# Moving the softmax-denominator round trip and several stores of the two attention loops to other DMA queues, with per-sequence lead fractions

A Trainium2 kernel in Tile, reviewed for correctness before it was run.

## The reference

~~~python
import jax, jax.numpy as jnp
from jax import lax
import numpy as np
D_MODEL = 1024
BATCH = 1
SEQ = 512
DEPTH = 1
DEC_BATCH = 1
DEC_SEQ = 1024
PAST_LEN = 128
GRID_W = 64
HEAD_DIM = 64
A_HEADS = 8
A_KV_HEADS = 2
A_GROUP = A_HEADS // A_KV_HEADS
B_HEADS = 8
NA_ROWS_MAX = 8
NA_COLS = 16
Q_BLOCK = 128
D_FF = 4 * D_MODEL
ROPE_THETA = 10000.0
ALPHA = (2 * DEPTH) ** 0.25
BETA = (8 * DEPTH) ** -0.25
EPS = 1e-6
A_Q = A_HEADS * HEAD_DIM
A_KV = A_KV_HEADS * HEAD_DIM
B_W = B_HEADS * HEAD_DIM
N_IN = A_Q + 2 * A_KV + 3 * B_W + 2 * D_MODEL
SPLIT_POINTS = [A_Q, A_Q + A_KV, A_Q + 2 * A_KV, A_Q + 2 * A_KV + B_W,
                A_Q + 2 * A_KV + 2 * B_W, A_Q + 2 * A_KV + 3 * B_W,
                A_Q + 2 * A_KV + 3 * B_W + D_MODEL]
RPB_R = 2 * NA_ROWS_MAX - 1
RPB_C = 2 * NA_COLS - 1
kernel_name = "hybrid_gqa_natten_deepnorm_encoder"
def _layer_norm(x):
    xf = x.astype(jnp.float32)
    mu = jnp.mean(xf, -1, keepdims=True)
    var = jnp.mean(jnp.square(xf - mu), -1, keepdims=True)
    return ((xf - mu) * lax.rsqrt(var + EPS)).astype(x.dtype)
def _layer_norm_affine(x, g, b):
    xf = x.astype(jnp.float32)
    mu = jnp.mean(xf, -1, keepdims=True)
    var = jnp.mean(jnp.square(xf - mu), -1, keepdims=True)
    y = (xf - mu) * lax.rsqrt(var + EPS) * g.astype(jnp.float32) + b.astype(jnp.float32)
    return y.astype(x.dtype)
def _rms_norm(x, g):
    xf = x.astype(jnp.float32)
    y = xf * lax.rsqrt(jnp.mean(jnp.square(xf), -1, keepdims=True) + EPS) * g.astype(jnp.float32)
    return y.astype(x.dtype)
def _axial_rope_tables(n_tok):
    t = np.arange(n_tok)
    n_pairs_axis = HEAD_DIM // 4
    inv_freq = 1.0 / (ROPE_THETA ** (np.arange(n_pairs_axis) * 2.0 / (HEAD_DIM // 2)))
    ang = np.concatenate([(t // GRID_W)[:, None] * inv_freq[None, :],
                          (t % GRID_W)[:, None] * inv_freq[None, :]], -1)
    return jnp.asarray(np.cos(ang), jnp.float32), jnp.asarray(np.sin(ang), jnp.float32)
def _apply_rope(x, cos, sin):
    xf = x.astype(jnp.float32).reshape(x.shape[:-1] + (HEAD_DIM // 2, 2))
    x0, x1 = xf[..., 0], xf[..., 1]
    c = cos[None, :, None, :]
    s = sin[None, :, None, :]
    out = jnp.stack([x0 * c - x1 * s, x0 * s + x1 * c], -1).reshape(x.shape)
    return out.astype(x.dtype)
def _gqa_attention(q, k, v):
    bn, s_len = q.shape[0], q.shape[1]
    nblk = s_len // Q_BLOCK
    qb = q.reshape(bn, nblk, Q_BLOCK, A_KV_HEADS, A_GROUP, HEAD_DIM).transpose(1, 0, 2, 3, 4, 5)
    scale = HEAD_DIM ** -0.5
    def one_block(qi):
        s = jnp.einsum('bqkgd,bskd->bkgqs', qi, k).astype(jnp.float32) * scale
        p = jax.nn.softmax(s, axis=-1).astype(v.dtype)
        return jnp.einsum('bkgqs,bskd->bqkgd', p, v)
    o = lax.map(one_block, qb)
    return o.transpose(1, 0, 2, 3, 4, 5).reshape(bn, s_len, A_Q)
def _neighbourhood_tables(n_tok):
    rows = n_tok // GRID_W
    kr = min(NA_ROWS_MAX, rows)
    t = np.arange(n_tok)
    r, c = t // GRID_W, t % GRID_W
    rs = np.clip(r - kr // 2, 0, rows - kr)
    cs = np.clip(c - NA_COLS // 2, 0, GRID_W - NA_COLS)
    kr_idx = rs[:, None] + np.arange(kr)[None, :]
    kc_idx = cs[:, None] + np.arange(NA_COLS)[None, :]
    key_idx = (kr_idx[:, :, None] * GRID_W + kc_idx[:, None, :]).reshape(n_tok, -1)
    dr = kr_idx - r[:, None] + (NA_ROWS_MAX - 1)
    dc = kc_idx - c[:, None] + (NA_COLS - 1)
    bias_idx = (dr[:, :, None] * RPB_C + dc[:, None, :]).reshape(n_tok, -1)
    return key_idx.astype(np.int32), bias_idx.astype(np.int32)
def _neighbourhood_attention(q, k, v, rpb):
    bn, s_len = q.shape[0], q.shape[1]
    key_idx, bias_idx = _neighbourhood_tables(s_len)
    nblk = s_len // GRID_W
    n_win = key_idx.shape[1]
    qb = q.reshape(bn, nblk, GRID_W, B_HEADS, HEAD_DIM).transpose(1, 0, 2, 3, 4)
    kidx = jnp.asarray(key_idx.reshape(nblk, GRID_W, n_win))
    bias = rpb.reshape(B_HEADS, -1)[:, jnp.asarray(bias_idx)].astype(jnp.float32)
    bias = bias.reshape(B_HEADS, nblk, GRID_W, n_win).transpose(1, 0, 2, 3)
    scale = HEAD_DIM ** -0.5
    def one_block(args):
        qi, ki, bi = args
        kg = k[:, ki]
        vg = v[:, ki]
        s = jnp.einsum('bqhd,bqwhd->bhqw', qi, kg).astype(jnp.float32) * scale + bi[None]
        p = jax.nn.softmax(s, axis=-1).astype(v.dtype)
        return jnp.einsum('bhqw,bqwhd->bqhd', p, vg)
    o = lax.map(one_block, (qb, kidx, bias))
    return o.transpose(1, 0, 2, 3, 4).reshape(bn, s_len, B_W)
def _encoder_layer(x, c, cos, sin, w_ada, b_ada, w_in, q_norm_a, k_norm_a, rpb_b,
                   w_out_a, w_out_b, w_out, ln_mix_g, ln_mix_b,
                   w_ff1, w_ff2, ln_ff_g, ln_ff_b):
    bn, s_len, _ = x.shape
    mod = jnp.dot(jax.nn.silu(c), w_ada) + b_ada
    sh1, sc1, g1, sh2, sc2, g2 = jnp.split(mod[:, None, :], 6, axis=-1)
    u = _layer_norm(x) * (1.0 + sc1) + sh1
    proj = jnp.dot(u, w_in)
    qa, ka, va, qb, kb, vb, ga, gb = jnp.split(proj, SPLIT_POINTS, axis=-1)
    qa = _apply_rope(_rms_norm(qa.reshape(bn, s_len, A_HEADS, HEAD_DIM), q_norm_a), cos, sin)
    ka = _apply_rope(_rms_norm(ka.reshape(bn, s_len, A_KV_HEADS, HEAD_DIM), k_norm_a), cos, sin)
    va = va.reshape(bn, s_len, A_KV_HEADS, HEAD_DIM)
    oa = jnp.dot(_gqa_attention(qa, ka, va), w_out_a)
    ob = jnp.dot(_neighbourhood_attention(
        qb.reshape(bn, s_len, B_HEADS, HEAD_DIM),
        kb.reshape(bn, s_len, B_HEADS, HEAD_DIM),
        vb.reshape(bn, s_len, B_HEADS, HEAD_DIM), rpb_b), w_out_b)
    mixed = jnp.dot(jax.nn.sigmoid(ga) * oa + jax.nn.sigmoid(gb) * ob, w_out)
    x = _layer_norm_affine(ALPHA * x + (1.0 + g1) * mixed, ln_mix_g, ln_mix_b)
    u = _layer_norm(x) * (1.0 + sc2) + sh2
    h = jnp.dot(jnp.square(jax.nn.relu(jnp.dot(u, w_ff1))), w_ff2)
    x = _layer_norm_affine(ALPHA * x + (1.0 + g2) * h, ln_ff_g, ln_ff_b)
    return x
def setup_inputs(seed: int = 0) -> dict:
    key = jax.random.key(seed)
    ks = jax.random.split(key, 20)
    f32 = jnp.float32
    nrm = lambda k, shape, s: jax.random.normal(k, shape, f32) * s
    return {
        "x_prompt": nrm(ks[0], (BATCH, SEQ, D_MODEL), 1.0),
        "x_sample": nrm(ks[1], (DEC_BATCH, DEC_SEQ, D_MODEL), 1.0),
        "c_prompt": nrm(ks[2], (BATCH, D_MODEL), 1.0),
        "c_sample": nrm(ks[3], (DEC_BATCH, D_MODEL), 1.0),
        "w_ada": nrm(ks[4], (DEPTH, D_MODEL, 6 * D_MODEL), 0.5 * D_MODEL ** -0.5),
        "b_ada": nrm(ks[5], (DEPTH, 6 * D_MODEL), 0.02),
        "w_in": nrm(ks[6], (DEPTH, D_MODEL, N_IN), D_MODEL ** -0.5),
        "q_norm_a": 1.0 + nrm(ks[7], (DEPTH, HEAD_DIM), 0.05),
        "k_norm_a": 1.0 + nrm(ks[8], (DEPTH, HEAD_DIM), 0.05),
        "rpb_b": nrm(ks[9], (DEPTH, B_HEADS, RPB_R, RPB_C), 0.1),
        "w_out_a": nrm(ks[10], (DEPTH, A_Q, D_MODEL), A_Q ** -0.5),
        "w_out_b": nrm(ks[11], (DEPTH, B_W, D_MODEL), B_W ** -0.5),
        "w_out": nrm(ks[12], (DEPTH, D_MODEL, D_MODEL), BETA * D_MODEL ** -0.5),
        "ln_mix_g": 1.0 + nrm(ks[13], (DEPTH, D_MODEL), 0.05),
        "ln_mix_b": nrm(ks[14], (DEPTH, D_MODEL), 0.02),
        "w_ff1": nrm(ks[15], (DEPTH, D_MODEL, D_FF), D_MODEL ** -0.5),
        "w_ff2": nrm(ks[16], (DEPTH, D_FF, D_MODEL), BETA * D_FF ** -0.5),
        "ln_ff_g": 1.0 + nrm(ks[17], (DEPTH, D_MODEL), 0.05),
        "ln_ff_b": nrm(ks[18], (DEPTH, D_MODEL), 0.02),
    }
def reference(x_prompt, x_sample, c_prompt, c_sample, w_ada, b_ada, w_in, q_norm_a, k_norm_a,
              rpb_b, w_out_a, w_out_b, w_out, ln_mix_g, ln_mix_b, w_ff1, w_ff2, ln_ff_g, ln_ff_b):
    cos_p, sin_p = _axial_rope_tables(x_prompt.shape[1])
    cos_s, sin_s = _axial_rope_tables(x_sample.shape[1])
    y_prompt = x_prompt
    y_sample = x_sample
    for l in range(DEPTH):
        layer_params = (w_ada[l], b_ada[l], w_in[l], q_norm_a[l], k_norm_a[l], rpb_b[l],
                        w_out_a[l], w_out_b[l], w_out[l], ln_mix_g[l], ln_mix_b[l],
                        w_ff1[l], w_ff2[l], ln_ff_g[l], ln_ff_b[l])
        y_prompt = _encoder_layer(y_prompt, c_prompt, cos_p, sin_p, *layer_params)
        y_sample = _encoder_layer(y_sample, c_sample, cos_s, sin_s, *layer_params)
    return (y_prompt, y_sample)
_drawn_inputs = setup_inputs
def setup_inputs(seed=0):
    import zlib
    import numpy as np
    out = dict(_drawn_inputs(seed))
    spreads = {}
    factors = {'q_norm_a': 8.0, 'k_norm_a': 8.0, 'rpb_b': 8.0, 'ln_mix_b': 2.807, 'ln_ff_b': 2.909}
    for name, (base, spread) in spreads.items():
        noise = np.random.default_rng([zlib.crc32(name.encode()), seed]).standard_normal(out[name].shape)
        drawn = base * np.exp(spread * noise) if base else spread * noise
        out[name] = __import__('jax').numpy.asarray(drawn.astype(out[name].dtype))
    for name, factor in factors.items():
        out[name] = (out[name] * factor).astype(out[name].dtype)
    return out
~~~

## The kernel before

This version passed the check below.

Parts that the change does not touch are left out, as marked.

~~~python
from contextlib import ExitStack
from functools import partial
import numpy as np
import concourse.bass as bass
import concourse.tile as tile
from concourse import mybir
from concourse.masks import make_identity
from concourse._compat import with_exitstack
F32 = mybir.dt.float32
F32R = mybir.dt.float32r
BF16 = mybir.dt.bfloat16
AF = mybir.ActivationFunctionType
ALU = mybir.AluOpType
AX = mybir.AxisListType
P = 128
D = 1024
KT = D // P
CH = 512
TT = CH // P
GW = 64
HD = 64
FF = 4096
ALPHA = 2.0 ** 0.25
EPS = 1e-6
KC0 = (0, 8, 24, 32)
RPB_W = 1009
NM = 26
MK = 3
LN = 0.35
AHEAD = 1
GQ = (0.55, 0.58)
AT = (1.02, 0.96)
LEAD = 0.05
NLEAD = 0.11
GAP = 8
HP = 1000
NEG = -1e30
class Kern:
# ... lines 39 to 62 left out
    def primed(g):
        first = next(g)
        def rest():
            yield first
            yield from g
        return rest()
# ... lines 69 to 75 left out
    def pool(self, name, side="left", bufs=1, **kw):
        st = ExitStack()
        p = st.enter_context(self.tc.tile_pool(name=name, bufs=bufs, side=side, reuse_waits="tile", **kw))
        return p, st
    def wunit(self, src, pool=None, tag="", bufs=4, gain=None, raws=None, engine=None):
        nc = self.nc
        if raws:
            raw = raws.tile([P, D], F32, tag="raw", name="raw", bufs=6)
        else:
            raw = self.W.tile([P, D], F32, tag="wraw", name="wraw", bufs=3)
        nc.sync.dma_start(raw, src)
        if gain is not None:
            nc.gpsimd.tensor_tensor(raw, raw, gain, op=ALU.mult)
        hi = (pool or self.W).tile([P, D], F32R, tag="whi" + tag, name="whi", bufs=bufs)
        lo = (pool or self.W).tile([P, D], F32R, tag="wlo" + tag, name="wlo", bufs=bufs)
# ... lines 91 to 93 left out
    def stream(self, srcs, ahead=AHEAD, **kw):
        srcs, units = list(srcs), []
        for i in range(len(srcs)):
            while len(units) < min(i + 1 + ahead, len(srcs)):
                units.append(self.wunit(srcs[len(units)], **kw))
            yield units[i]
    def load_twice(self, dst, src):
# ... lines 101 to 107 left out
    def mm3s(self, out, l, r, start, stop):
        mm = self.nc.tensor.matmul
        for i, (x, y) in enumerate(((l[0], r[0]), (l[0], r[1]), (l[1], r[0]))):
            mm(out, x, y, start=start and i == 0, stop=stop and i == 2)
            if self.small:
                self.small.pop(0)()
            yield
    def drain(self):
        while self.small:
            self.small.pop(0)()
    def dps(self):
        self.nd += 1
        return self.psD[self.nd % len(self.psD)].tile([P, CH], F32, tag="D", name="D")
# ... lines 121 to 123 left out
    def rstd_steps(self, pool, out, var, scale, n):
        nc = self.nc
        ve = pool.tile([P, n], F32, tag="rs_v", name="rs_v", bufs=4)
        t = pool.tile([P, n], F32, tag="rs_t", name="rs_t", bufs=4)
        nc.vector.tensor_scalar(ve, var, scale, EPS, op0=ALU.mult, op1=ALU.add)
        nc.gpsimd.tensor_tensor(out, ve, self.mhalf[:, :n], op=ALU.pow)
        yield
        self.tc.keep_in_program_order(nc.vector.tensor_tensor(t, out, out, op=ALU.mult))
# ... lines 132 to 134 left out
    def ln_row(self, pool, mv, xt):
        nc = self.nc
        st = pool.tile([P, 2, 6], F32, tag="bn_st", name="bn_st", bufs=4)
# ... lines 138 to 140 left out
    def ln_steps(self, pool, xts, tag, out, n=TT):
        mv = pool.tile([P, n, 2], F32, tag="mv" + tag, name="mv", bufs=2)
        rs = pool.tile([P, n], F32, tag="rs" + tag, name="rs", bufs=2)
# ... lines 144 to 149 left out
    def ln_stats(self, pool, xts, tag):
        out = []
        for _ in self.ln_steps(pool, xts, tag, out, len(xts)):
            pass
        return out
# ... lines 155 to 158 left out
    def mod_steps(self, pool, xns, s, sh0, sc0, kt, vector=False):
# ... lines 160 to 165 left out
        u = pool.tile([P, CH], F32, tag="uf", name="uf", bufs=3)
# ... lines 167 to 172 left out
    def setup(self):
# ... lines 174 to 176 left out
        C = self.C
        self.W, W_st = self.pool("wts")
        self.ctx.enter_context(W_st)
        self.dr = self.ctx.enter_context(tc.tile_pool(name="dr", bufs=1, space=bass.MemoryType.DRAM))
        self.ident = C.tile([P, P], F32, name="ident")
        make_identity(nc, self.ident)
        self.mhalf = C.tile([P, 40], F32, name="mhalf")
        nc.vector.memset(self.mhalf, -0.5)
        self.modc = C.tile([P, 2, 48], F32, name="modc")
        self.bcol = C.tile([P, 48], F32, name="bcol")
    def mod_pool(self):
        self.cpool, self.csb_st = self.pool("csb")
        self.csb = self.cpool.tile([P, 2, D], F32, name="csb")
    def mod_first(self, pool, xns, upool, U):
        nc, a = self.nc, self.a
        ct = pool.tile([P, KT, 2], F32, name="ct")
        sg = pool.tile([P, KT, 2], F32, name="sg")
        cs = pool.tile([P, KT, 4], F32R, name="cs")
# ... lines 195 to 200 left out
        nc.vector.tensor_scalar(self.bcol[:, 8:16], self.bcol[:, 8:16], 1.0, None, op0=ALU.add)
        pairs = lambda x: x.rearrange("p s (j n) -> p s j n", n=KT)
        unit = lambda i: self.wunit(a["wada_k"][i], raws=pool, engine=nc.gpsimd if i % 2 else nc.vector)
        def sums(b):
            ps = self.dps()
            for h in range(2):
                for i, w in enumerate(unit(2 * b + h)):
                    for k in range(4):
                        nc.tensor.matmul(ps[0:4, 0:256], cs[:, h * 4 + k, :], w[:, k * 256:(k + 1) * 256],
                                         start=h == 0 and i == 0 and k == 0, stop=h == 1 and i == 1 and k == 3)
            return ps
        ahead = sums(0)
        yield
        for b in range(KT):
# ... lines 215 to 217 left out
            row = pool.tile([4, 256], F32, tag="mrow", name="mrow", bufs=2)
# ... lines 219 to 229 left out
        for s in range(2):
            cb = pool.tile([P, D], F32, tag="cb", name="cb", bufs=1)
            nc.sync.dma_start(self.csb[:, s], a["c"][s].partition_broadcast(P))
            nc.scalar.activation(cb, self.csb[:, s], AF.Sigmoid)
            nc.vector.tensor_tensor(self.csb[:, s], self.csb[:, s], cb, op=ALU.mult)
    def mod_column(self, nt, w, pool):
        for s in range(2):
            junk = pool.tile([P, D], BF16, tag="junk", name="junk", bufs=1)
            self.nc.vector.tensor_tensor_reduce(junk, w, self.csb[:, s, :], 1.0, 0.0, ALU.mult, ALU.add,
                                                accum_out=self.modc[:, s, nt:nt + 1])
    def mod_rest(self, n0, n1):
        for nt in range(n0, n1):
            w = self.W.tile([P, D], F32, tag="wraw", name="wraw", bufs=3)
# ... lines 243 to 245 left out
    def mod_finish(self, pool):
# ... lines 247 to 253 left out
        for s in range(2):
            for gi, c0 in ((0, 16), (1, 40)):
                ps = self.dps()
                nc.tensor.transpose(ps[0:8, 0:P], self.modc[:, s, c0:c0 + 8], self.ident)
                g = pool.tile([8, P], F32, tag="grow", name="grow", bufs=2)
                nc.vector.tensor_copy(g, ps[0:8, 0:P])
                d = self.dr.tile([D], F32, name=f"grow_{s}_{gi}")
                nc.sync.dma_start(d.rearrange("(n p) -> n p", p=P), g)
                self.grow[s, gi] = d
    def u_load(self, ch, pool, t):
        seq, t0 = ch
        xt = pool.tile([P, D], F32, tag="xt", name="xt", bufs=8)
# ... lines 266 to 278 left out
    def u_steps(self, seq, xns, pool, upool, U, kt):
# ... lines 280 to 283 left out
        uh = upool.tile([P, CH], F32R, tag="uh", name="uh")
        ul = upool.tile([P, CH], F32R, tag="ul", name="ul")
# ... lines 286 to 316 left out
    def stack(self, pool, src, dsts, scale=None, perm=False):
        nc = self.nc
        for j in range(2):
            t = pool.tile([P, CH], F32R, tag="stk", name="stk", bufs=5)
# ... lines 321 to 333 left out
    def rope_norm(self, pool, rq, rk):
        nc = self.nc
        rs, steps = [], []
        for xs, nh in ((rq, 8), (rk, 2)):
            n = TT * nh
            ss = pool.tile([P, n], F32, tag=f"ss{nh}", name="ss", bufs=1)
            rs.append(pool.tile([P, n], F32, tag=f"rsr{nh}", name="rsr", bufs=1))
            for t in range(TT):
                q = pool.tile([P, 512], F32, tag="rt", name="rt", bufs=2)[:, :nh * HD]
                nc.scalar.activation(q, xs[t], AF.Square)
                nc.vector.tensor_reduce(ss[:, t * nh:(t + 1) * nh], q.rearrange("p (h d) -> p h d", d=HD),
                                        axis=AX.X, op=ALU.add)
            steps.append(self.rstd_steps(pool, rs[-1], ss, 1.0 / HD, n))
            next(steps[-1])
            yield
        for st in steps:
            for _ in st:
                pass
        yield rs
    def rope(self, pool, rq, nh, rs, cg, sg):
        nc = self.nc
        n = nh * HD
        v3 = lambda x: x.rearrange("p (h d) -> p h d", d=HD)
        nc.vector.tensor_tensor(v3(rq), v3(rq), rs.unsqueeze(2).broadcast_to([P, nh, HD]), op=ALU.mult)
        t2 = pool.tile([P, 512], F32, tag="rt", name="rt", bufs=2)[:, :n]
        cb = cg.unsqueeze(1).broadcast_to([P, nh, HD])
        sb = sg.unsqueeze(1).broadcast_to([P, nh, HD]).rearrange("p h (i two) -> p h i two", two=2)
        nc.gpsimd.tensor_tensor(v3(t2), v3(rq), cb, op=ALU.mult)
        q2 = pool.tile([P, n], F32, tag=f"q2_{nh}", name="q2", bufs=4)
        v4 = lambda x: x.rearrange("p (h i two) -> p h i two", two=2, i=HD // 2)
        for e in range(2):
            nc.vector.tensor_tensor(v4(q2)[:, :, :, e], v4(rq)[:, :, :, 1 - e], sb[:, :, :, e], op=ALU.mult)
        nc.gpsimd.tensor_tensor(q2, q2, t2, op=ALU.add)
        return q2
    def rope_tables(self, pool, t0):
        nc, a = self.nc, self.a
        cs = pool.tile([P, 2, TT, HD], F32, tag="rcs", name="rcs", bufs=1)
        for j, nm in enumerate(("cos", "sin")):
            nc.sync.dma_start(cs[:, j], a[nm][t0:t0 + CH].rearrange("(t p) d -> p t d", p=P))
        out = []
        for nm in ("q_norm", "k_norm"):
            g = pool.tile([P, 2, HD], F32, tag="g" + nm, name="g", bufs=1)
            nc.sync.dma_start(g[:, 0], a[nm].partition_broadcast(P))
            if nm == "q_norm":
                nc.gpsimd.tensor_scalar(g[:, 0], g[:, 0], HD ** -0.5, None, op0=ALU.mult)
            gv = g.rearrange("p j (i two) -> p j i two", two=2)
            for e in range(2):
                nc.gpsimd.tensor_copy(gv[:, 1, :, e], gv[:, 0, :, 1 - e])
            t = pool.tile([P, 2, TT, HD], F32, tag="t" + nm, name="rtab", bufs=1)
            for j in range(2):
                nc.gpsimd.tensor_tensor(t[:, j], cs[:, j], g[:, j].unsqueeze(1).broadcast_to([P, TT, HD]), op=ALU.mult)
            out.append(t)
        return out
# ... lines 387 to 395 left out
    def proj(self, ch, U, pool):
        nc, a = self.nc, self.a
        seq, t0 = ch
        sl = slice(t0, t0 + CH)
        s = self.scr[seq]
        ws = self.stream([a["wvb"][i] for i in range(4)] + [a["wq"][i] for i in range(4)]
                         + [a["wkv"][i] for i in range(2)] + [a["wst"][i] for i in range(8)])
        tq, tk = self.rope_tables(pool, t0)
        done = 0
        ps = []
# ... lines 406 to 408 left out
        for t in range(TT):
            v = pool.tile([P, CH], F32, tag="rq", name="vb", bufs=4)
            nc.scalar.activation(v, ps[t], AF.Copy)
            r = t0 // GW + 2 * t
            for hp in range(4):
                for i in range(2):
# ... lines 415 to 421 left out
        for t in range(TT):
            r = pool.tile([P, 512], F32, tag="rq", name="rq", bufs=4)
# ... lines 424 to 432 left out
        for t in range(TT):
            r = pool.tile([P, P], F32, tag="rk", name="rk", bufs=4)
            nc.scalar.activation(r, ps[t][:, 0:128], AF.Copy)
            rk.append(r)
            vh = pool.tile([P, 2, 2, HD], F32R, tag="vhl", name="vhl", bufs=2)
            pv = ps[t][:, 128:256].rearrange("p (k d) -> p k d", d=HD)
            nc.scalar.activation(vh[:, :, 0, :], pv, AF.Copy)
            nc.vector.tensor_tensor(vh[:, :, 1, :], pv, vh[:, :, 0, :], op=ALU.subtract)
            r = t0 + t * P
            nc.sync.dma_start(s["va"][r:r + P, :], vh.bitcast(F32).rearrange("p a b d -> p (a b d)"))
        next(norm)
# ... lines 444 to 470 left out
    def gates(self, chs, Us, pool, func):
        nc, a = self.nc, self.a
        for i, w in enumerate(self.stream(a["wst"][8 + i] for i in range(16))):
            for (seq, t0), U in zip(chs, Us):
                ps = []
                yield from self.wstats(w, U, ps)
                g = pool.tile([P, CH], F32, tag="gst", name="gst", bufs=2)
                nc.scalar.activation(g, ps[0], func)
                nc.sync.dma_start(self.scr[seq]["g"][i][:, t0:t0 + CH], g)
                for _ in range(GAP if len(self.psD) == 1 else 0):
                    yield
            yield (i + 1) / 16.0
    def gqa(self, seq, pool, psp):
        nc = self.nc
        T = self.T[seq]
        s = self.scr[seq]
        nh, nk = T // CH, T // P
        blocks = [(kv, h, qc) for kv in range(2) for h in range(4 * kv, 4 * kv + 4) for qc in range(nh)]
        KV, Qs = {}, {}
        LAG, DEPTH = (1, 2) if nh > 1 else (1, 1)
        def load(kv, h):
            if kv is not None and kv not in KV:
                K = []
                for r in range(2):
                    k = pool.tile([P, T], F32R, tag=f"K{r}", name="K", bufs=2)
                    o = 64 * (r if kv == 0 else 1 - r)
                    self.load_twice(k, s["ka"][kv][o:o + 64, :])
                    K.append(k)
                V = pool.tile([P, nk, P], F32R, tag="V", name="V", bufs=2)
                nc.sync.dma_start(V.bitcast(F32), s["va"][:, kv * P:(kv + 1) * P].rearrange("(k p) d -> p k d", p=P))
                KV[kv] = (K, V)
            if h not in Qs:
                Q = pool.tile([P, T], F32R, tag="Q", name="Q", bufs=2)
                nc.sync.dma_start(Q.bitcast(F32), s["qa"][h])
                Qs[h] = Q
        def scores(blk, qt):
            kv, h, qc = blk
            K, Q = KV[kv][0], Qs[h]
            got = []
            q = Q[:, qc * CH + qt * P:qc * CH + (qt + 1) * P]
            def product(k, r):
                if not got:
                    got.append(psp.tile([P, T], F32, tag="ST" if nh == 1 else "S", name="S", bufs=3 if nh == 1 else 2))
                nc.tensor.matmul(got[0][:, k * CH:(k + 1) * CH], q, K[r][:, k * CH:(k + 1) * CH],
                                 start=r == 0, stop=r == 1)
            def softmax():
                S = got[0]
                m = pool.tile([P, 1], F32, tag="m", name="m", bufs=4)
                nc.vector.tensor_reduce(m, S[:, :T], axis=AX.X, op=ALU.max, negate=True)
                p = pool.tile([P, T], F32, tag="P", name="P", bufs=8 + LAG)
                if qt == 0:
                    Z[blk] = pool.tile([P, TT], F32, tag="z", name="z", bufs=3)
                z = Z[blk]
                nc.scalar.activation(p, S[:, :T], AF.Exp, bias=m, scale=1.0, accum_out=z[:, qt:qt + 1])
                if qt == TT - 1:
                    nc.vector.reciprocal(z, z)
                    nc.sync.dma_start(s["za"][h][qc * CH:(qc + 1) * CH].rearrange("(t p) -> p t", p=P), Z.pop(blk))
                Ps[blk].append(p)
            return [partial(product, k, r) for k in range(nh) for r in range(2)], softmax
        def turns(blk, k):
            got = []
            def turn(qt):
                if not got:
                    got.append(psp.tile([P, CH], F32, tag="ST" if nh == 1 else "T", name="T", bufs=3 if nh == 1 else 2))
                nc.tensor.transpose(got[0][:, qt * P:(qt + 1) * P], Ps[blk][qt][:, k * P:(k + 1) * P], self.ident)
            def split():
                tp = got[0]
                ph = pool.tile([P, CH], F32R, tag="ph", name="ph", bufs=2 + DEPTH + (nh > 1))
                pl = pool.tile([P, CH], F32R, tag="pl", name="pl", bufs=2 + DEPTH + (nh > 1))
                nc.scalar.activation(ph, tp, AF.Copy)
                nc.vector.tensor_tensor(pl, tp, ph, op=ALU.subtract)
                pend.append((blk, k, ph, pl))
            return [partial(turn, qt) for qt in range(TT)], split
        def products():
            blk, k, ph, pl = pend.pop(0)
            V = KV[blk[0]][1]
            def product(i, p):
                if k == 0 and i == 0:
                    acc[blk] = psp.tile([P, CH], F32, tag="A", name="A", bufs=1)
                nc.tensor.matmul(acc[blk], V[:, k, :], p, start=k == 0 and i == 0, stop=k == nk - 1 and i == 1)
            return [partial(product, 0, ph), partial(product, 1, pl)], (blk if k == nk - 1 else None)
        def finish(blk):
            kv, h, qc = blk
            a = acc.pop(blk)
            t = pool.tile([64, CH], F32, tag="ot", name="ot", bufs=1)
            nc.scalar.activation(t, a[64:128], AF.Copy)
            o = pool.tile([64, CH], F32, tag="o", name="o", bufs=1)
            nc.vector.tensor_tensor(o, a[0:64], t, op=ALU.add)
            nc.gpsimd.tensor_tensor(o, o, zr.pop(blk), op=ALU.mult)
            nc.sync.dma_start(s["oa"][h * 64:(h + 1) * 64, qc * CH:(qc + 1) * CH], o)
        def norms(blk):
            kv, h, qc = blk
            zr[blk] = pool.tile([64, CH], F32, tag="zr", name="zr", bufs=1)
            nc.sync.dma_start(zr[blk], s["za"][h][qc * CH:(qc + 1) * CH].partition_broadcast(64))
        Ps, acc, pend, Z, zr = {b: [] for b in blocks}, {}, [], {}, {}
        load(*blocks[0][:2])
        yield LEAD
        kq = nk // TT
        first = [(b, qt) for b in blocks for qt in range(TT)]
        second = [None] * (TT + LAG) + [(b, k) for b in blocks for k in range(nk)]
        second[:TT + LAG] = [None] * (kq * (TT + LAG))
        steps = len(second) // kq + 1
        for i in range(steps):
            bigs, softmax = [], None
            if i < len(first):
                blk, qt = first[i]
                if qt == 1:
                    n = i // TT
                    if n + 1 < len(blocks):
                        load(blocks[n + 1][0], blocks[n + 1][1])
                    if n + nh < len(blocks):
                        load(None, blocks[n + nh][1])
                bigs, softmax = scores(blk, qt)
            for j in range(kq):
                small, split = [], None
                if kq * i + j < len(second) and second[kq * i + j]:
                    small, split = turns(*second[kq * i + j])
                    if second[kq * i + j][1] == nk // 2:
                        norms(second[kq * i + j][0])
                big, end = bigs[j * 2:j * 2 + 2], None
                hold = DEPTH + (pend[0][1] == 0) if pend else 0
                n = len(pend) - DEPTH + 1 if small else 2
                while pend and n > 0 and (len(pend) >= hold or not small):
                    b, e = products()
                    big, end, n = big + b, end or e, n - 1
                for n in range(max(len(small), len(big))):
                    for x in (small, big):
                        if n < len(x):
                            x[n]()
                    yield LEAD + (1.0 - LEAD) * (i + (j + (n + 1.0) / TT) / kq) / (steps + 1)
                with self.tc.high_priority(HP):
                    if split:
                        split()
# ... lines 604 to 615 left out
    def na(self, seq, pool, psp):
        nc, a = self.nc, self.a
        T = self.T[seq]
        s = self.scr[seq]
        rows = T // GW
        nrt = rows // 8
        KR = 12 if nrt > 1 else 8
        ng, NK = KR // 4, KR * 32
        mask = pool.tile([P, nrt * 4, NK], BF16, name="mask")
        nc.gpsimd.dma_start(mask, a["mask%d" % seq])
        heads, vals = {}, {}
        def load(h):
            if h in heads:
                return heads[h]
            if h % 2 == 0:
                V = pool.tile([P, 4, rows // 4, P], F32, tag="V", name="V", bufs=2)
# ... lines 632 to 638 left out
            Q = pool.tile([P, T], F32R, tag="Q", name="Q", bufs=2)
            nc.sync.dma_start(Q.bitcast(F32), s["qb"][h])
            K = []
            for r in range(2):
                k = pool.tile([P, T], F32R, tag=f"K{r}", name="K", bufs=2)
# ... lines 644 to 648 left out
        def load_bias(h):
            W = pool.tile([P, RPB_W], F32, tag="Wb", name="Wb", bufs=3)
# ... lines 651 to 654 left out
        def bias(h, rt, b):
            W = tables[h]
            ro = 4 * rt - 8 * rt + 7
            f0 = 1471 - 64 * (ro + 4) - (KC0[b] - 16 * b + 15) - 16
            wm = pool.tile([P, NK], F32, tag="wm", name="wm", bufs=4)
            wv = bass.AP(tensor=W.tensor, offset=W.offset + f0, ap=[list(W.ap[0]), [-64, KR], [-1, 32]])
            nc.gpsimd.tensor_tensor(wm.rearrange("p (r c) -> p r c", c=32), wv,
                                    mask[:, rt * 4 + b, :].rearrange("p (r c) -> p r c", c=32), op=ALU.add)
            biases[h, rt, b] = wm
        def scores(h, rt, b):
            Q, K = load(h)
            kr0 = 4 * rt
            wm = biases.pop((h, rt, b))
            got = []
            q = Q[:, rt * CH + b * P:rt * CH + (b + 1) * P]
            def product(r):
                if not got:
                    got.append(psp.tile([P, NK], F32, tag="S" if nrt > 1 else "ST", name="S", bufs=2 if nrt > 1 else 3))
                nc.tensor.matmul(got[0], q, K[r][:, kr0:kr0 + KR, KC0[b]:KC0[b] + 32], start=r == 0, stop=r == 1)
            def softmax():
                sb = pool.tile([P, NK], F32, tag="sb", name="sb", bufs=2)
                m = pool.tile([P, 1], F32, tag="m", name="m", bufs=4)
                nc.vector.tensor_tensor_reduce(sb, got[0], wm, 1.0, -3e38, ALU.add, ALU.max, accum_out=m)
                nc.vector.tensor_scalar(m, m, -1.0, None, op0=ALU.mult)
                p = pool.tile([P, NK], F32, tag="P", name="P", bufs=4)
                if b == 0:
                    Z[h, rt] = pool.tile([P, 4], F32, tag="z", name="z", bufs=3)
                z = Z[h, rt]
                nc.scalar.activation(p, sb, AF.Exp, bias=m, scale=1.0, accum_out=z[:, b:b + 1])
                if b == 3:
                    nc.vector.reciprocal(z, z)
                    nc.sync.dma_start(s["zb"][h][rt * CH:(rt + 1) * CH].rearrange("(b p) -> p b", p=P), Z.pop((h, rt)))
                return p
            return [partial(product, r) for r in range(2)], softmax
        def turns(p):
            got = []
            def turn(g):
                if not got:
                    got.append(psp.tile([P, NK], F32, tag="T" if nrt > 1 else "ST", name="T", bufs=2 if nrt > 1 else 3))
                nc.tensor.transpose(got[0][:, g * P:(g + 1) * P], p[:, g * P:(g + 1) * P], self.ident)
            def copy():
                pt = pool.tile([P, NK], F32, tag="pt", name="pt", bufs=3)
                nc.scalar.activation(pt, got[0], AF.Copy)
                return pt
            return [partial(turn, g) for g in range(ng)], copy
        def weigh(h, rt, b, pt, g):
            if b == 0 and g == 0:
                acc[h, rt] = psp.tile([P, CH], F32, tag="A", name="A", bufs=2 if nrt > 1 else 1)
            nc.tensor.matmul(acc[h, rt][0:64, b * P:(b + 1) * P],
                             vals[h // 2][:, b, rt + g, (h % 2) * 64:(h % 2) * 64 + 64],
                             pt[:, g * P:(g + 1) * P], start=g == 0, stop=g == ng - 1)
        def finish(h, rt, acc):
            o = pool.tile([64, CH], F32, tag="o", name="o", bufs=2)
            v = lambda x: x.rearrange("p (b r c) -> p b r c", b=4, c=16)
            nc.vector.tensor_tensor(o.rearrange("p (r b c) -> p b r c", b=4, c=16), v(acc[0:64]), v(zr.pop((h, rt))),
                                    op=ALU.mult)
            nc.sync.dma_start(s["ob"][h * 64:(h + 1) * 64, rt * CH:(rt + 1) * CH], o)
        items = [(h, rt, b) for h in range(8) for rt in range(nrt) for b in range(4)]
        def norms(h, rt):
            zr[h, rt] = pool.tile([64, CH], F32, tag="zr", name="zr", bufs=1)
            nc.sync.dma_start(zr[h, rt], s["zb"][h][rt * CH:(rt + 1) * CH].partition_broadcast(64))
        acc, ps, pts, Z, zr = {}, [], [], {}, {}
        load_bias(0)
        load(0)
        load_bias(1)
        for it in items[:3]:
            bias(*it)
        yield NLEAD
        n = len(items)
        for i in range(n + 3):
            if i + 3 < n:
                bias(*items[i + 3])
            if i + 4 * nrt < n and i % (4 * nrt) == 0:
                load(items[i + 4 * nrt][0])
            if i + 8 * nrt < n and i % (4 * nrt) == 0:
                load_bias(items[i + 8 * nrt][0])
            big, softmax = scores(*items[i]) if i < n else ([], None)
            small, copy = turns(ps.pop(0)) if 2 <= i < n + 2 else ([], None)
            if i >= 3:
                it, pt = items[i - 3], pts.pop(0)
                big = big + [partial(weigh, *it, pt, g) for g in range(ng)]
            for j in range(max(len(big), len(small))):
                for x in (big, small):
                    if j < len(x):
                        x[j]()
                with self.tc.high_priority(HP):
                    if softmax and j == 1:
                        ps.append(softmax())
                    if copy and j == ng - 1:
                        pts.append(copy())
                yield NLEAD + (1.0 - NLEAD) * (i + (j + 1.0) / (2 + ng)) / (n + 3)
            if i >= 2 and i < n + 2 and items[i - 2][2] == 3:
                norms(*items[i - 2][:2])
            if i >= 3 and it[2] == 3:
                finish(it[0], it[1], acc.pop(it[:2]))
    def affine(self, x, mu, rs, g, b):
        nc = self.nc
        nc.vector.scalar_tensor_tensor(x, x, mu, g, op0=ALU.subtract, op1=ALU.mult)
        nc.vector.scalar_tensor_tensor(x, x, rs, b, op0=ALU.mult, op1=ALU.add)
    def out_merge(self, ch, pool, M):
        nc, a = self.nc, self.a
        seq, t0 = ch
        sl = slice(t0, t0 + CH)
        s = self.scr[seq]
        O = []
        for nm in ("oa", "ob"):
            for k in range(4):
                raw = self.W.tile([P, CH], F32, tag="wraw", name="wraw", bufs=3)
                nc.sync.dma_start(raw, s[nm][k * P:(k + 1) * P, sl])
                oh = pool.tile([P, CH], F32R, tag="oh", name="oh", bufs=8)
                ol = pool.tile([P, CH], F32R, tag="ol", name="ol", bufs=8)
# ... lines 766 to 770 left out
        for n, (hi, lo) in enumerate(ws):
            ts = []
            for j in range(2):
# ... lines 774 to 778 left out
                g = pool.tile([P, CH], F32, tag="og", name="og", bufs=4)
# ... lines 780 to 783 left out
                ts.append(g)
            nc.gpsimd.tensor_tensor(ts[0], ts[0], ts[1], op=ALU.add)
            mh = pool.tile([P, CH], F32R, tag="mh", name="mh", bufs=8)
            ml = pool.tile([P, CH], F32R, tag="ml", name="ml", bufs=8)
# ... lines 788 to 791 left out
    def out_mix(self, ch, M, R, pool, cst):
        nc, a = self.nc, self.a
        seq, t0 = ch
        g1 = cst.tile([P, D], F32, tag="g1", name="g1")
        nc.sync.dma_start(g1, self.grow[seq, 0].partition_broadcast(P))
        ws = self.primed(self.stream(a["wo"][i] for i in range(8)))
        yield
        R.extend(pool.tile([P, D], F32, tag="r", name="r", bufs=4) for _ in range(TT))
        for hf in range(2):
# ... lines 801 to 811 left out
            for t in range(TT):
                x = pool.tile([P, CH], F32, tag="ox", name="ox", bufs=2)
                nc.sync.dma_start(x, self.x[seq][t0 + t * P:t0 + (t + 1) * P, hs])
                nc.vector.tensor_tensor(R[t][:, hs], ps[t], g1[:, hs], op=ALU.mult)
                nc.vector.scalar_tensor_tensor(R[t][:, hs], x, ALPHA, R[t][:, hs], op0=ALU.mult, op1=ALU.add)
    def out_norm(self, ch, R, pool):
        nc = self.nc
        seq, t0 = ch
        s = self.scr[seq]
        sl = slice(t0, t0 + CH)
        ln = []
        for i, _ in enumerate(self.ln_steps(pool, R, "o", ln)):
            yield 0.05 * (i + 1)
        mv, rs = ln
        for t in range(TT):
            self.affine(R[t], mv[:, t, 0:1], rs[:, t:t + 1], self.lnmg, self.lnmb)
            nc.sync.dma_start(s["x1"][t0 + t * P:t0 + (t + 1) * P, :], R[t])
            yield 0.2 + 0.1 * (t + 1)
        ln = []
# ... lines 831 to 839 left out
    def ff_load(self, ch, upool, tag):
        nc = self.nc
        seq, t0 = ch
        U = []
        for k in range(KT):
            raw = self.W.tile([P, CH], F32, tag="wraw", name="wraw", bufs=3)
            nc.sync.dma_start(raw, self.scr[seq]["u2"][k][:, t0:t0 + CH])
            uh = upool.tile([P, CH], F32R, tag="uh" + tag, name="uh", bufs=8)
            ul = upool.tile([P, CH], F32R, tag="ul" + tag, name="ul", bufs=8)
# ... lines 849 to 852 left out
    def ff(self, chs, Us, ws, pool, ypool, cst):
        nc, a = self.nc, self.a
        G = 4
        Y = None
        ng = FF // P // G
        steps, done = float(ng * (G + 1) * len(chs)), 0
        for gi in range(ng):
            last = gi == ng - 1
            g2 = None
            if last:
                g2 = self.ff_consts(cst(), chs[0][0])
                for c, (seq, t0) in enumerate(chs):
                    for t in range(TT):
                        y = Y[c][t]
                        x1 = self.W.tile([P, D], F32, tag="wraw", name="wraw", bufs=3)
                        nc.sync.dma_start(x1, self.scr[seq]["x1"][t0 + t * P:t0 + (t + 1) * P, :])
                        nc.gpsimd.tensor_tensor(y, y, g2, op=ALU.mult)
                        nc.vector.scalar_tensor_tensor(y, x1, ALPHA, y, op0=ALU.mult, op1=ALU.add)
            W2 = []
            for cs in ([[c] for c in range(len(chs))] if last else [range(len(chs))]):
                H = []
                for f in range(G):
                    ps = self.wstat(next(ws), [Us[c] for c in cs])
                    if len(W2) < G:
                        W2.append(self.wunit(a["w2"][gi * G + f], gain=g2))
                    row = {}
                    for c, p in zip(cs, ps):
                        h = pool.tile([P, CH], F32, tag="h", name="h", bufs=2)
                        nc.scalar.activation(h, p, AF.Relu)
                        nc.vector.tensor_tensor(h, h, p, op=ALU.mult)
                        hh = pool.tile([P, CH], F32R, tag="hh", name="hh", bufs=8)
                        hl = pool.tile([P, CH], F32R, tag="hl", name="hl", bufs=8)
# ... lines 885 to 887 left out
                    H.append(row)
                    done += len(cs)
                    yield done / steps
                if Y is None:
                    Y = [[ypool.tile([P, D], F32, tag="y", name="y", bufs=8) for _ in range(TT)] for _ in chs]
                late = None
                for c in cs:
# ... lines 895 to 912 left out
                    done += 1
                    yield done / steps
                if last:
                    self.ff_store(cst(), *late, tail=cs[-1] == len(chs) - 1)
    def ff_consts(self, cst, seq):
        nc, a = self.nc, self.a
        g2 = cst.tile([P, D], F32, tag="g2", name="g2")
        nc.sync.dma_start(g2, self.grow[seq, 1].partition_broadcast(P))
        if seq == 0:
            self.lnfg = cst.tile([P, D], F32, name="lnfg")
            self.lnfb = cst.tile([P, D], F32, name="lnfb")
            nc.sync.dma_start(self.lnfg, a["lnfg"].partition_broadcast(P))
            nc.sync.dma_start(self.lnfb, a["lnfb"].partition_broadcast(P))
        return g2
    def ff_store(self, cst, ch, t, y, mv, rs, tail=False):
        nc = self.nc
        seq, t0 = ch
        mu = mv[:, 0, 0:1]
        nm = cst.tile([P, 1], F32, tag="nmf", name="nm", bufs=3)
        nc.vector.scalar_tensor_tensor(nm, mu, -1.0, rs, op0=ALU.mult, op1=ALU.mult)
        for hf in ((1, 0) if tail else (0, 1)):
            hs = slice(hf * CH, (hf + 1) * CH)
            if tail and hf == 0:
                self.affine(y[:, hs], mu, rs, self.lnfg[:, hs], self.lnfb[:, hs])
            else:
                nc.scalar.activation(y[:, hs], y[:, hs], AF.Identity, scale=rs, bias=nm)
                nc.vector.tensor_tensor(y[:, hs], y[:, hs], self.lnfg[:, hs], op=ALU.mult)
                (nc.vector if tail else nc.gpsimd).tensor_tensor(y[:, hs], y[:, hs], self.lnfb[:, hs], op=ALU.add)
            nc.sync.dma_start(self.y[seq][t0 + t * P:t0 + (t + 1) * P, hs], y[:, hs])
    def scratch(self):
        self.scr = []
        for q in range(2):
            T = self.T[q]
            t = lambda nm, sh: self.dr.tile(sh, F32, name=f"{nm}{q}")
            self.scr.append(dict(
                qa=[t(f"qa{h}_", [P, T]) for h in range(8)], ka=[t(f"ka{h}_", [P, T]) for h in range(2)],
                va=t("va_", [T, 2 * P]), qb=[t(f"qb{h}_", [P, T]) for h in range(8)],
                kb=[t(f"kb{h}_", [P, T]) for h in range(8)], vb=[t(f"vb{h}_", [256, T // 256, P]) for h in range(4)],
                g=[t(f"g{i}_", [P, T]) for i in range(16)], za=[t(f"za{h}_", [T]) for h in range(8)], zb=[t(f"zb{h}_", [T]) for h in range(8)], oa=t("oa_", [512, T]), ob=t("ob_", [512, T]),
                x1=t("x1_", [T, D]), u2=[t(f"u2{i}_", [P, T]) for i in range(KT)]))
    def run(self):
# ... lines 954 to 961 left out
        def psum(name, **kw):
            st = ExitStack()
            return st.enter_context(tc.tile_pool(name=name, space=bass.MemoryType.PSUM, reuse_waits="tile", **kw)), st
# ... lines 965 to 983 left out
        UP = []
# ... lines 985 to 988 left out
        XP, XS = [self.u_load(pc, xp, t) for t in range(TT)], [[], []]
# ... lines 990 to 998 left out
        mp_st.close()
        def lead():
            yield 0.5
            XS[0].extend(self.u_load(scs[0], xp, t) for t in range(TT))
# ... lines 1003 to 1017 left out
        US = [[], []]
# ... lines 1019 to 1061 left out
        self.lnmg = cst.tile([P, D], F32, name="lnmg")
        self.lnmb = cst.tile([P, D], F32, name="lnmb")
# ... lines 1064 to 1066 left out
        R = []
        mix = self.out_mix(pc, M, R, tmp, cst)
        next(mix)
        for i, c in enumerate(chs):
# ... lines 1071 to 1076 left out
            R = []
# ... lines 1078 to 1085 left out
            if i == 1:
                UF = self.ff_load(pc, upF, "p")
# ... lines 1088 to 1104 left out
        US = [self.ff_load(scs[0], late["u"], "s"), self.ff_load(scs[1], upF, "p")]
# ... lines 1106 to 1119 left out
def _mask(rows):
    nrt = rows // 8
    KR = 12 if nrt > 1 else 8
# ... lines 1123 to 1163 left out
_OUTS = {"y_prompt": (512, 1024), "y_sample": (1024, 1024)}
def kernel(**inputs):
# ... lines 1166 to 1169 left out
    a = {n: nc.dram_tensor("in_" + n, x.shape, mybir.dt.from_np(x.dtype), kind="ExternalInput").ap()
         for n, x in arrays.items()}
    for n, shape in _OUTS.items():
        a[n] = nc.dram_tensor("out_" + n, shape, F32, kind="ExternalOutput").ap()
# ... lines 1174 to 1179 left out
~~~

## The change

The change takes small stores and loads off the SP queue. Gate, `oa` and `ob` stores and the broadcast loads of the reciprocal sums go to the GpSimd queue, and the `za`/`zb` stores go to the ScalarE queue. Those `za`/`zb` stores are issued one or two steps after the softmax that completes them, so the ScalarE queue does not stall on the VectorE reciprocal. `LEAD` and `NLEAD` become one value per sequence, and for the short sequence the last NATTEN multiply moves to GpSimd after a PSUM copy.

~~~diff
--- before.py
+++ after.py
@@ -29,10 +29,10 @@
 LN = 0.35
 AHEAD = 1
 GQ = (0.55, 0.58)
 AT = (1.02, 0.96)
-LEAD = 0.05
-NLEAD = 0.11
+LEAD = (0.06, 0.1)
+NLEAD = (0.1, 0.16)
 GAP = 8
 HP = 1000
 NEG = -1e30
 class Kern:
@@ -475,9 +475,9 @@
                 ps = []
                 yield from self.wstats(w, U, ps)
                 g = pool.tile([P, CH], F32, tag="gst", name="gst", bufs=2)
                 nc.scalar.activation(g, ps[0], func)
-                nc.sync.dma_start(self.scr[seq]["g"][i][:, t0:t0 + CH], g)
+                nc.gpsimd.dma_start(self.scr[seq]["g"][i][:, t0:t0 + CH], g)
                 for _ in range(GAP if len(self.psD) == 1 else 0):
                     yield
             yield (i + 1) / 16.0
     def gqa(self, seq, pool, psp):
@@ -523,9 +523,8 @@
                 z = Z[blk]
                 nc.scalar.activation(p, S[:, :T], AF.Exp, bias=m, scale=1.0, accum_out=z[:, qt:qt + 1])
                 if qt == TT - 1:
                     nc.vector.reciprocal(z, z)
-                    nc.sync.dma_start(s["za"][h][qc * CH:(qc + 1) * CH].rearrange("(t p) -> p t", p=P), Z.pop(blk))
                 Ps[blk].append(p)
             return [partial(product, k, r) for k in range(nh) for r in range(2)], softmax
         def turns(blk, k):
             got = []
@@ -556,23 +555,27 @@
             nc.scalar.activation(t, a[64:128], AF.Copy)
             o = pool.tile([64, CH], F32, tag="o", name="o", bufs=1)
             nc.vector.tensor_tensor(o, a[0:64], t, op=ALU.add)
             nc.gpsimd.tensor_tensor(o, o, zr.pop(blk), op=ALU.mult)
-            nc.sync.dma_start(s["oa"][h * 64:(h + 1) * 64, qc * CH:(qc + 1) * CH], o)
+            nc.gpsimd.dma_start(s["oa"][h * 64:(h + 1) * 64, qc * CH:(qc + 1) * CH], o)
         def norms(blk):
             kv, h, qc = blk
             zr[blk] = pool.tile([64, CH], F32, tag="zr", name="zr", bufs=1)
-            nc.sync.dma_start(zr[blk], s["za"][h][qc * CH:(qc + 1) * CH].partition_broadcast(64))
+            nc.gpsimd.dma_start(zr[blk], s["za"][h][qc * CH:(qc + 1) * CH].partition_broadcast(64))
         Ps, acc, pend, Z, zr = {b: [] for b in blocks}, {}, [], {}, {}
         load(*blocks[0][:2])
-        yield LEAD
+        lead = LEAD[seq]
+        yield lead
         kq = nk // TT
         first = [(b, qt) for b in blocks for qt in range(TT)]
         second = [None] * (TT + LAG) + [(b, k) for b in blocks for k in range(nk)]
         second[:TT + LAG] = [None] * (kq * (TT + LAG))
         steps = len(second) // kq + 1
         for i in range(steps):
             bigs, softmax = [], None
+            if i % TT == 1 and 1 < i <= len(first):
+                kv, h, qc = blk = first[i - 2][0]
+                nc.scalar.dma_start(s["za"][h][qc * CH:(qc + 1) * CH].rearrange("(t p) -> p t", p=P), Z.pop(blk))
             if i < len(first):
                 blk, qt = first[i]
                 if qt == 1:
                     n = i // TT
@@ -596,9 +599,9 @@
                 for n in range(max(len(small), len(big))):
                     for x in (small, big):
                         if n < len(x):
                             x[n]()
-                    yield LEAD + (1.0 - LEAD) * (i + (j + (n + 1.0) / TT) / kq) / (steps + 1)
+                    yield lead + (1.0 - lead) * (i + (j + (n + 1.0) / TT) / kq) / (steps + 1)
                 with self.tc.high_priority(HP):
                     if split:
                         split()
                     if end:
@@ -682,9 +685,8 @@
                 z = Z[h, rt]
                 nc.scalar.activation(p, sb, AF.Exp, bias=m, scale=1.0, accum_out=z[:, b:b + 1])
                 if b == 3:
                     nc.vector.reciprocal(z, z)
-                    nc.sync.dma_start(s["zb"][h][rt * CH:(rt + 1) * CH].rearrange("(b p) -> p b", p=P), Z.pop((h, rt)))
                 return p
             return [partial(product, r) for r in range(2)], softmax
         def turns(p):
             got = []
@@ -705,30 +707,39 @@
                              pt[:, g * P:(g + 1) * P], start=g == 0, stop=g == ng - 1)
         def finish(h, rt, acc):
             o = pool.tile([64, CH], F32, tag="o", name="o", bufs=2)
             v = lambda x: x.rearrange("p (b r c) -> p b r c", b=4, c=16)
-            nc.vector.tensor_tensor(o.rearrange("p (r b c) -> p b r c", b=4, c=16), v(acc[0:64]), v(zr.pop((h, rt))),
-                                    op=ALU.mult)
-            nc.sync.dma_start(s["ob"][h * 64:(h + 1) * 64, rt * CH:(rt + 1) * CH], o)
+            v2 = lambda x: x.rearrange("p (r b c) -> p b r c", b=4, c=16)
+            ov, zv = v2(o), v(zr.pop((h, rt)))
+            if nrt > 1:
+                nc.vector.tensor_tensor(ov, v(acc[0:64]), zv, op=ALU.mult)
+            else:
+                nc.vector.tensor_copy(ov, v(acc[0:64]))
+                nc.gpsimd.tensor_tensor(ov, ov, zv, op=ALU.mult)
+            nc.gpsimd.dma_start(s["ob"][h * 64:(h + 1) * 64, rt * CH:(rt + 1) * CH], o)
         items = [(h, rt, b) for h in range(8) for rt in range(nrt) for b in range(4)]
         def norms(h, rt):
             zr[h, rt] = pool.tile([64, CH], F32, tag="zr", name="zr", bufs=1)
-            nc.sync.dma_start(zr[h, rt], s["zb"][h][rt * CH:(rt + 1) * CH].partition_broadcast(64))
+            nc.gpsimd.dma_start(zr[h, rt], s["zb"][h][rt * CH:(rt + 1) * CH].partition_broadcast(64))
         acc, ps, pts, Z, zr = {}, [], [], {}, {}
         load_bias(0)
         load(0)
         load_bias(1)
         for it in items[:3]:
             bias(*it)
-        yield NLEAD
+        lead = NLEAD[seq]
+        yield lead
         n = len(items)
         for i in range(n + 3):
             if i + 3 < n:
                 bias(*items[i + 3])
             if i + 4 * nrt < n and i % (4 * nrt) == 0:
                 load(items[i + 4 * nrt][0])
             if i + 8 * nrt < n and i % (4 * nrt) == 0:
                 load_bias(items[i + 8 * nrt][0])
+            if i >= 1 and i - 1 < n and items[i - 1][2] == 3:
+                h, rt = items[i - 1][:2]
+                nc.scalar.dma_start(s["zb"][h][rt * CH:(rt + 1) * CH].rearrange("(b p) -> p b", p=P), Z.pop((h, rt)))
             big, softmax = scores(*items[i]) if i < n else ([], None)
             small, copy = turns(ps.pop(0)) if 2 <= i < n + 2 else ([], None)
             if i >= 3:
                 it, pt = items[i - 3], pts.pop(0)
@@ -741,9 +752,9 @@
                     if softmax and j == 1:
                         ps.append(softmax())
                     if copy and j == ng - 1:
                         pts.append(copy())
-                yield NLEAD + (1.0 - NLEAD) * (i + (j + 1.0) / (2 + ng)) / (n + 3)
+                yield lead + (1.0 - lead) * (i + (j + 1.0) / (2 + ng)) / (n + 3)
             if i >= 2 and i < n + 2 and items[i - 2][2] == 3:
                 norms(*items[i - 2][:2])
             if i >= 3 and it[2] == 3:
                 finish(it[0], it[1], acc.pop(it[:2]))
~~~

## The check

The check is the build for the chip, then a run in the instruction-level simulator with its race detector on. The run must end, and the outputs must be finite and agree with the reference within bounds. The ways it can end:

A. it passes
B. a data race: two accesses to the same memory (SBUF, PSUM or DRAM) that nothing orders, a PSUM bank conflict among them
C. a semaphore race: a wait that different increments can meet, or an increment or clear that is not ordered with a wait and can change what the wait sees
D. deadlock or hang: instructions wait on each other for ever, whether the build finds the cycle, the simulator stops, or the run times out
E. NaN or inf turns up in an output or on the way
F. wrong values: finite, but they differ from the reference by more than the check allows
G. a read of memory that was never written or still holds another tile's data, or an access out of bounds
H. the build refuses the kernel: no space, an operand or instruction that the hardware rules do not allow, or a check of the builder such as low-precision accumulation
I. the chip stops the program with an error

## The review, before the run

The riskiest part is the DRAM round trip of the softmax sums. A `z` tile is stored to `s["za"]` or `s["zb"]`, and `norms` reads it back with `partition_broadcast(64)`. Before the change, each softmax stored its own sums, so no block could be missed. Now the main loops issue the stores, and their guards must cover every block.

**NATTEN store.** The guard is `i >= 1 and i - 1 < n and items[i - 1][2] == 3`, with `i` running to n+2.
- The last item, index n-1, is stored at i = n, so every (h, rt) is covered.
- The softmax of item n-1 is traced in trip n-1, the store in trip n, and `norms` at the end of trip n+1. `finish` follows in trip n+2. The order is sound.

**GQA store.** The guard is `i % TT == 1 and 1 < i <= len(first)`, and the block is `first[i - 2][0]`.
- With TT = 4, block m has its last softmax at i = 4m+3 and its store at i = 4m+5.
- For the prompt, T = 512, nh = 1, there are 8 blocks and `len(first)` is 32. The accepted trips are 5, 9, ..., 29. Trip 29 uses `first[27]`, which is block 6. Block 7 needs i = 33, which `i <= len(first)` rejects.
- For the sample, nh = 2, there are 16 blocks and `len(first)` is 64. The last accepted trip is 61, which is block 14. Block 15 needs i = 65.
- The loop does reach those trips: `steps` is 4·nb+6, or 38 and 70. Only the guard excludes them. The index would be valid, since i-2 = 31 is the last entry.
- The omitted lines are unchanged. The old code popped `Z` inside softmax, so nothing there makes up for the missing store.

The read still happens. `norms` is called when `second[...][1] == nk // 2`, which for block m is trip 4m+7. Block 7 of the prompt therefore loads `za[7]` at trip 35.
- In the prompt the DRAM tile `za7_0` has no writer at all. This read has nothing behind it.
- In the sample, elements 512 to 1023 of `za[7]` are never written.
- If the build let the read through, it would find NaN in the simulator. The multiply `o, o, zr.pop(blk)` takes `zr` into rows 448 to 511 of `oa` and on to the outputs.

**Checked and found safe.**
- `z` slots: three buffers. Block m is stored at 4m+5 and block m+3 first writes at 4m+12. The unstored last tile blocks nobody.
- `Z.pop(blk)` for the accepted trips: the key is set at trip 4m and popped once.
- Rebinding `kv, h, qc, blk` and `h, rt` in the generators: the helpers unpack their own values, and `blk` is set again before use.
- `zr`, one buffer: the GpSimd load waits for the previous `finish` multiply through Tile's dependencies, as it did on SP.
- Queue changes: Tile tracks the tiles and creates the waits. All the moved DMAs are fp32 to fp32, and none touches PSUM.
- New NATTEN finish: VectorE reads PSUM and writes `o`, then GpSimd multiplies two SBUF operands. This respects the Trainium skill's PSUM page, which bars GpSimd from PSUM. The view r·b·c = 8·4·16 = 512 matches.
- Numerics: the product order is unchanged, and the lead fractions only pace the generators.

The least trusted place is the upper bound in the GQA store guard. The remaining doubt is the form of the failure: a refused read of an unwritten tile, a NaN downstream, or a build error.

Chances: A 3%, B 2%, C 1%, D 4%, E 31%, F 2%, G 47%, H 9%, I 1%.

Forecast: G

## The result

The version produced NaN or inf.

~~~text
NonfiniteError: za7_0_126 has 32768 nan elements, 100%
~~~

## The repair

A later version passed the same check. Against the failing version:

~~~diff
--- before.py
+++ after.py
@@ -566,19 +566,19 @@
         lead = LEAD[seq]
         yield lead
         kq = nk // TT
         first = [(b, qt) for b in blocks for qt in range(TT)]
         second = [None] * (TT + LAG) + [(b, k) for b in blocks for k in range(nk)]
         second[:TT + LAG] = [None] * (kq * (TT + LAG))
         steps = len(second) // kq + 1
         for i in range(steps):
             bigs, softmax = [], None
-            if i % TT == 1 and 1 < i <= len(first):
+            if i % TT == 1 and 1 < i <= len(first) + 1:
                 kv, h, qc = blk = first[i - 2][0]
                 nc.scalar.dma_start(s["za"][h][qc * CH:(qc + 1) * CH].rearrange("(t p) -> p t", p=P), Z.pop(blk))
             if i < len(first):
                 blk, qt = first[i]
                 if qt == 1:
                     n = i // TT
                     if n + 1 < len(blocks):
                         load(blocks[n + 1][0], blocks[n + 1][1])
                     if n + nh < len(blocks):
~~~

## Why

The fault is the upper bound of the guard on the moved store in `gqa`:

`if i % TT == 1 and 1 < i <= len(first):`

The body stores the reciprocal sums of `first[i - 2][0]`. With TT = 4, block m runs its four score steps in trips 4m to 4m+3, so its `z` tile is complete after trip 4m+3 and its store falls in trip 4m+5. For the last of nb blocks that is trip 4(nb-1)+5 = 4nb+1. `len(first)` is 4nb, so of the nb store trips the guard rejects just that one.

For the prompt, nb = 8 and `len(first)` is 32. Stores happen in trips 5, 9, ..., 29, for blocks 0 to 6. Block 7, which is head 7, needs trip 33. The loop gets there, since `second` has 5 + 32 entries and `steps` is 38, but the guard is false.

Before the change, `softmax` issued the store itself under `if qt == TT - 1:`, once per block, and no bound was involved. The change deleted that line.

The reader was kept. `norms` runs when the k of `second` equals `nk // 2`, which for block m is trip 4m+7, so trip 35 for block 7. It loads `s["za"][h][qc * CH:(qc + 1) * CH].partition_broadcast(64)` from a DRAM tile that nothing has written. The simulator fills such memory with NaN.

The message agrees in name and in count. The scratch tile of head 7 in sequence 0 is named `za7_0`. It holds 512 values, and the broadcast to 64 partitions reads 64 × 512 = 32768 elements, all NaN. A store of `z` would have covered only 512, so the count points to the broadcast load. The suffix `_126` in the message is not explained by the code shown.

The sample has the same gap. With nb = 16, `len(first)` is 64 and block 15 needs trip 65, so elements 512 to 1023 of its `za[7]` stay unwritten. The one error shown names the prompt only, so this half is arithmetic, not run.

The repair changes one condition, to `1 < i <= len(first) + 1`. Trips 33 and 65 are now accepted. There `first[i - 2]` is the last entry, and `Z` still holds the tile of the last block. The next trips with remainder 1, 37 and 69, stay excluded, so nothing is popped twice. The store is traced in trip 33, two trips before the load in trip 35. Every `za` slice now has its writer before its reader, so this is a cure and not a silenced check. The repaired version passed.

The rest of the change stays in the passing version and is not the fault: the queue moves, the per-sequence `LEAD` and `NLEAD`, and the PSUM copy in the NATTEN `finish`. The matching NATTEN guard, `i >= 1 and i - 1 < n`, bounds the index of the item, and its loop runs to i = n + 2, so it reaches the last one.

## On a chip

The fault would do harm on a chip: head 7's output would be scaled by whatever the scratch DRAM happened to hold, for the whole prompt and for the second half of the sample. That rests on the code. Nothing shown says what unwritten HBM contains, so the result could be finite and wrong, or NaN.

## The review in hindsight

The review named the cause and the place, but forecast G where the result was E. The deciding step was listing the accepted trips against the needed ones: "Block 7 needs i = 33, which `i <= len(first)` rejects". It then checked that the loop reaches trip 33 and that `norms` still loads the slice in trip 35.

The wording of G, "a read of memory that was never written", fits the cause, so the miss lies in how the run would report it. The review named a refused read, a NaN downstream and a build error, and gave no rule for ranking them. Its remark "This read has nothing behind it" is true but does not say that a read of an unwritten tile is refused. Each `za` tile is an F32 DRAM tile from the `dr` pool and has a name of its own for each head and sequence. For F32 DRAM memory that was never written, the simulator's rule is the NaN fill, which the review did mention as the alternative. Following that rule to the first instruction that reads the data, the broadcast load, leads to a non-finite report and to E.

## What to carry to other kernels

When a store moves out of the code that finishes its data into a delayed step of an outer loop, write out the trip of the last item and compare it with the guard. A delay of d trips needs the bound to extend past the last producing trip by d, and a bound on the item's index, as in the NATTEN guard here, is easier to check; the loop itself must also run that far. Then check that every reader of the stored data still has a writer in an earlier trip. A scratch tile that loses its only writer showed up in this simulator as NaN at its first read, with an element count that matches the reading pattern.
